# A change to a kernel

A Trainium2 kernel in raw Bass. Each change is traced through the code before it is run; then its result is given, and at the end why.

## The inputs

From the reference program:

~~~python
D_MODEL = 1024
BATCH = 1
SEQ = 512
DEPTH = 2
N_Q_HEADS = 8
N_KV_HEADS = 2
HEAD_DIM = 64
ATTN_WIDTH = N_Q_HEADS * HEAD_DIM
KV_WIDTH = N_KV_HEADS * HEAD_DIM
WINDOW = 128
ATTN_BLOCK = 128
GMLP_GROUPS = 4
GMLP_GROUP_DIM = 128
GMLP_WIDTH = GMLP_GROUPS * GMLP_GROUP_DIM
CHUNK = 128
SPLITS = (ATTN_WIDTH, KV_WIDTH, KV_WIDTH, ATTN_WIDTH,
          GMLP_WIDTH, GMLP_WIDTH, GMLP_WIDTH, D_MODEL, D_MODEL)
IN_WIDTH = sum(SPLITS)
ALPHA = (2 * DEPTH) ** 0.25
BETA = (8 * DEPTH) ** -0.25
LN_EPS = 1e-5
NSA_HEADS = 8
NSA_GROUPS = 2
NSA_HPG = NSA_HEADS // NSA_GROUPS
CMP_LEN = 32
CMP_STRIDE = 16
CMP_HIDDEN = 256
SEL_BLK = 64
N_SEL = 16
WINDOW_2 = 512
DSA_HEADS = 8
DSA_KV_RANK = 128
IDX_HEADS = 8
IDX_DIM = 64
DSA_TOPK = 256
DIFF_HEADS = 8
DIFF_DIM = 64
D_FF = 4 * D_MODEL
NUM_BUCKETS = 32
MAX_DISTANCE = 128
REL_HEADS = NSA_HEADS + DSA_HEADS
QBLK = 128
N_EVEN = (DEPTH + 1) // 2
N_ODD = DEPTH // 2
ALPHA_2 = (2 * DEPTH) ** 0.25
BETA_2 = (8 * DEPTH) ** -0.25
def setup_inputs(seed=0):
    out = dict(first_inputs(seed))
    for name, value in second_inputs(seed + 1).items():
        if name != "x":
            out[name + "_2"] = value
    return out
def setup_inputs(seed=0):
    import zlib
    import numpy as np
    out = dict(_drawn_inputs(seed))
    spreads = {}
    factors = {'b_in': 8.0,
     'attn_sinks': 8.0,
     'gmlp_ln_g': 8.0,
     'gmlp_ln_b': 8.0,
     'w_spatial': 2.811,
     'b_spatial': 8.0,
     'ada_b_2': 3.633,
     'nsa_pe_k_2': 8.0,
     'nsa_w1_k_2': 3.494,
     'nsa_w2_k_2': 3.588,
     'dsa_kv_norm_2': 8.0,
     'diff_subln_2': 8.0}
    for name, (base, spread) in spreads.items():
        noise = np.random.default_rng([zlib.crc32(name.encode()), seed]).standard_normal(out[name].shape)
        drawn = base * np.exp(spread * noise) if base else spread * noise
        out[name] = __import__('jax').numpy.asarray(drawn.astype(out[name].dtype))
    for name, factor in factors.items():
        out[name] = (out[name] * factor).astype(out[name].dtype)
    return out
~~~

## The kernel

This version passes the check below. Parts that the changes do not touch are left out, as marked.

~~~python
from contextlib import ExitStack
import math
import numpy as np
import concourse.bass as bass
from concourse import mybir
ALU = mybir.AluOpType
ACT = mybir.ActivationFunctionType
F32 = mybir.dt.float32
F32R = mybir.dt.float32r
AX_X = mybir.AxisListType.X
P = 128
S = 512
# ... lines 13 to 76 left out
class Plan:
# ... lines 78 to 100 left out
    def job(self, kind, h, l=0, m=0):
# ... lines 102 to 112 left out
        j.before = None
# ... lines 114 to 117 left out
        if j.has_pt:
# ... lines 119 to 124 left out
            elif kind in ("cmp", "sel", "win"):
# ... lines 126 to 135 left out
    def s_units(self, j):
# ... lines 137 to 139 left out
        elif j.kind == "cmp":
# ... lines 141 to 144 left out
    def t_units(self, j):
# ... lines 146 to 149 left out
        elif j.kind == "cmp":
# ... lines 151 to 291 left out
        j.before = None
# ... lines 293 to 359 left out
class Steps:
    def __init__(self, eng, sem):
        self.eng, self.sem, self.n = eng, sem, 0
    def step(self, ins):
        self.n += 1
        return ins.then_inc(self.sem, 1)
    def settle(self):
        self.eng.wait_ge(self.sem, self.n)
def two_blocks(nc, a, out):
    pl = make_plan()
    u = pl.units
    bias_rows = nc.dram_tensor("bias_rows", (16, P, TW), F32, kind="Internal").ap()
    with ExitStack() as ctx:
        def sb(name, cols):
            return ctx.enter_context(nc.sbuf_tensor(name, [P, cols], F32))
        def sem(name):
            return ctx.enter_context(nc.semaphore(name))
        cols = sb("cols", N_A + N_B + N_C)
        adac = sb("adac", 2 * 48)
        ident = sb("ident", P)
        mean_w = sb("mean_w", P)
        head_w = sb("head_w", 15)
        tril = sb("tril", P)
        negm = sb("negm", 4 * ZSLOTS)
        sums = sb("sums", 4 * ZSLOTS)
        recips = sb("recips", 4 * ZSLOTS)
        esink = sb("esink", 4 * ZSLOTS)
        sinks = sb("sinks", 2 * HEADS)
        nsinks = sb("nsinks", 2 * HEADS)
        stats = sb("stats", 4 * 6 + 4 * 2 + 4)
        cact = sb("cact", KT)
        ones = sb("ones", 1)
# ... lines 392 to 397 stand in the diff
        X0, HH0, HL0, MIX0, RAW0, W0 = 0, 4096, 8192, 12288, 16384, 24576
        REST = W0 + 2 * SPLITS * PART
        raw = at("raw", RAW0, RING * CHUNK)
        w_hi = at("w_hi", W0, SPLITS * PART, F32R)
        w_lo = at("w_lo", W0 + SPLITS * PART, SPLITS * PART, F32R)
        zarea = at("zarea", W0, 4 * 1280)
        x = at("x", X0, KT * S)
        x_lo = at("x_lo", X0, KT * S, F32R)
        hi32, hi_r = at("hi32", HH0, KT * S), at("hi_r", HH0, KT * S, F32R)
        lo32, lo_r = at("lo32", HL0, KT * S), at("lo_r", HL0, KT * S, F32R)
        mix = at("mix", MIX0, KT * S)
        rest = at("rest", REST, 21248)
        psum = ctx.enter_context(nc.psum_tensor("psum", [P, 8, 512], F32))
        def tile(t, i, n=S):
            return t[:, i * n:(i + 1) * n]
        def X(t):
            return tile(x, t)
        def H(t):
            return tile(lo32, t)
        def stat_row():
            return R(acc_at)
        def dev_row():
            return M(7)
        def HI(t):
            return tile(hi_r, t).bitcast(F32)
        def M(t):
            return tile(mix, t)
# ... lines 425 to 467 left out
        lamc = small[:, 0:4]
# ... lines 469 to 500 left out
        act_drained = sem("act_drained")
        dve_drained = sem("dve_drained")
        z_ready = sem("z_ready")
        m_ready = sem("m_ready")
        p_ready = sem("p_ready")
        sink_ready = sem("sink_ready")
        s_ready = sem("s_ready")
        pv_done = sem("pv_done")
        o_drained = sem("o_drained")
        landed = [sem(f"landed{i}") for i in range(RING)]
        part_used = sem("part_used")
        w_hi_ready = sem("w_hi_ready")
        w_lo_ready = sem("w_lo_ready")
        hi_ready = sem("hi_ready")
        op_ready = sem("op_ready")
        acc_ready = sem("acc_ready")
        const_in, x_in, rows_in = sem("const_in"), sem("x_in"), sem("rows_in")
        vec_in, tab_in = sem("vec_in"), sem("tab_in")
        e_in, r_in, uv_in, lam_sem = sem("e_in"), sem("r_in"), sem("uv_in"), sem("lam_sem")
        t_in = [sem(f"t_in{i}") for i in range(3)]
        memsets, bias_out = sem("memsets"), sem("bias_out")
        c_ready, ada_ready = sem("c_ready"), sem("ada_ready")
        ws_masked = sem("ws_masked")
        vg_gelu, vn_norm, vn_ready = sem("vg_gelu"), sem("vn_norm"), sem("vn_ready")
        uz_ready, yg_ready = sem("uz_ready"), sem("yg_ready")
        sig_ready, merged = sem("sig_ready"), sem("merged")
        res_scaled = sem("res_scaled")
# ... lines 528 to 533 stand in the diff
        bc_ready = sem("bc_ready")
        nsink_ready = sem("nsink_ready")
        std_ready, var_ready = sem("std_ready"), sem("var_ready")
# ... lines 537 to 543 stand in the diff
        sq_ready, rms_ready, sel_ready = sem("sq_ready"), sem("rms_ready"), sem("sel_ready")
        lam_ready, lam_dots = sem("lam_ready"), sem("lam_dots")
        y_out = sem("y_out")
        dve_own, pool_own = sem("dve_own"), sem("pool_own")
        drained_by = {"act": act_drained, "dve": dve_drained, "z": z_ready}
        def freed(eng, token):
            kind, n = token
            if kind == "unit":
                eng.wait_ge(psum_full, u[n].full)
            else:
                eng.wait_ge({"used": part_used, "split": w_lo_ready, "acc": acc_ready}[kind], n)
        def bcast(ap, n, off=0):
            return bass.AP(tensor=ap.tensor, offset=ap.offset + off, ap=[[0, P], [1, n]])
        def full(eng, key):
            eng.wait_ge(psum_full, u[key].full)
            return psum[:, u[key].bank, :]
        def taken(eng, key):
            eng.wait_ge(drained_by[u[key].who], u[key].drained)
        block = ctx.enter_context(nc.Block())
        ev = a["ev_w_in_2"][0]
        at1 = {"q": 0, "kv": 512, "za": 768, "u": 1280, "vg": 1792, "zg": 2304, "g": 2816}
        ate = {"iq": 1944, "dq": 1304, "nq": 0, "c": 512, "s": 768, "w": 1024}
        def pieces(name):
            kind = name[0] if isinstance(name, tuple) else name
            every, ks = slice(0, P), slice(0, KT)
            def plain(w, c0, n, kt=KT):
                return (kt, n), [(every, slice(0, kt), slice(0, n),
# ... lines 571 to 637 left out
        def part_source(view, src):
# ... lines 639 to 643 left out
            return view[:, :, c * HD:(c + 1) * HD].unsqueeze(2).to_broadcast([P, view.shape[1], 2, HD])
# ... lines 645 to 694 left out
        def _(pe):
            made = [0]
            def begin(key):
# ... lines 698 to 703 left out
                return psum[:, unit.bank, :]
# ... lines 705 to 753 left out
            def scores(j):
# ... lines 755 to 769 left out
                elif j.kind == "cmp":
# ... lines 771 to 775 left out
                else:
# ... lines 777 to 779 left out
                    elif j.kind == "dsa":
# ... lines 781 to 791 left out
            def transposes(j):
# ... lines 793 to 799 left out
                elif j.kind == "cmp":
# ... lines 801 to 811 left out
            def values(j):
# ... lines 813 to 819 left out
                bank = psum[:, 6 + j.o % 2, :]
# ... lines 821 to 829 left out
                elif j.kind == "cmp":
                    mm = nc.tensor.matmul(bank[hf, :], vct[0:NCMP, hf], pt[0:NCMP, 0:512], start=True, stop=False,
                                          skip_group_check=True)
                else:
                    for kb in range(4):
# ... lines 835 to 839 left out
                        elif j.kind == "dsa":
# ... lines 841 to 889 left out
            def average(bank, tile_, start, stop):
                return nc.tensor.matmul(psum[:, bank, :], mean_w[:, :], tile_, start=start, stop=stop,
                                        skip_group_check=True)
            def first_mean(n):
                pe.wait_ge(sum_ready, 8 * n + 3)
                average(6, M(7), True, True).then_inc(stat_full, 1)
            def early_squares(n):
                pe.wait_ge(sum_ready, 8 * n + 4)
                average(7, M(0), True, False)
                pe.wait_ge(sum_ready, 8 * n + 5)
                average(7, M(2), False, False)
            def last_stats(n):
                pe.wait_ge(sum_ready, 8 * n + 8)
                average(6, M(1), True, False)
                average(7, M(4), False, False)
# ... lines 905 to 907 left out
                average(7, M(6), False, False)
                pe.wait_ge(ln_squared, 8 * n + 8)
                average(7, M(7), False, True).then_inc(stat_full, 1)
# ... lines 911 to 1004 left out
            def mlp_pe(i, op):
                for half in range(2):
                    for t in range(16 * half, 16 * half + 16):
                        if t == 0:
                            dense_pair([("m1", i, 0), ("m1", i, 1)], [("m1", i, 0)] * 2, H_OP, op)
                        elif t > 1:
# ... lines 1011 to 1144 left out
        def _(act):
            def sqrt(out_, in_, bias):
                nc.scalar.activation(out_, in_, ACT.Sqrt, bias=bias).then_inc(std_ready, 1)
# ... lines 1148 to 1189 left out
            act.dma_start(bias_rows, bias_sb.unsqueeze(1).to_broadcast([16, P, TW])).then_inc(bias_out, 16)
# ... lines 1191 to 1207 left out
                if j.kind == "swa":
                    act.wait_ge(m_ready, j.mr)
                    spans = [(qb, (0, 128, 384, 640)[qb], 256 if qb else 128) for qb in range(4)]
                else:
                    spans = [(qb, ZOFF[qb], (qb + 1) * P) for qb in ORDER]
                for i, (qb, c, n) in enumerate(spans):
                    if j.kind != "swa":
                        act.wait_ge(z_ready, j.z0 + i + 1)
                    nc.scalar.activation(z[:, c:c + n], z[:, c:c + n], ACT.Exp, bias=stat4(negm, j, qb), scale=-1.0,
                                         accum_out=stat4(sums, j, qb)).then_inc(p_ready, 1)
                if j.kind == "swa":
                    h = HEADS * j.l + j.h
                    nc.scalar.activation(stat4(esink, j), stat4(negm, j), ACT.Exp, bias=sinks[:, h:h + 1])\
                        .then_inc(sink_ready, 1)
                if j.kind not in ("swa", "cmp") and j.t_last and j.ti + 3 < len(tables):
                    load_table(j.ti + 3)
            def drain_t(j):
                if not j.has_pt:
                    return
                pt = ptbuf(j)
                if j.pt >= 2:
                    act.wait_ge(pv_done, j.pt - 1)
                if j.kind == "cmp":
                    drain(("T", j.J, 0), pt[0:NCMP, 0:512], m=slice(0, NCMP))
                else:
                    drain(("T", j.J, 0), pt[:, 0:512])
# ... lines 1234 to 1241 stand in the diff
            def squares(n, tiles):
                for t in tiles:
                    act.wait_ge(ln_centered, 8 * n + t + 1)
                    nc.scalar.activation(M(t), X(t), ACT.Square).then_inc(ln_squared, 1)
            def offset_d(n):
# ... lines 1247 to 1259 stand in the diff
                squares(n, (6,))
                pace(key + (7,))
                squares(n, (7,))
                offset_d(n)
            def offset_tiles(n):
                c = vec_a(0, "ln_b") if n == 0 else 32 * (n - 1) + 8
                if n:
                    act.wait_ge(ccols_ready, 4 * n)
                for t in range(KT):
                    act.wait_ge(ln_scaled, 8 * n + t + 1)
                    src, b = (H(t), ccols) if n else (X(t), cols)
                    nc.scalar.activation(tile(hi_r, t), src, ACT.Identity, bias=b[:, c + t:c + t + 1])\
                        .then_inc(hi_ready, 1)
            def block_2_loads():
                for dst, src in ((kvnorm, bcast(a["dsa_kv_norm_2"], P)), (future, a["future"])):
                    act.dma_start(dst, src).then_inc(mask_in, 16)
                e_loads = [(uk_raw, a["dsa_w_uk_2"][0].rearrange("r h d -> r (h d)"))]
                for i, name in enumerate(("nsa_w2_k_2", "nsa_w2_v_2")):
                    e_loads.append((w2kv[:, 128 * i:128 * i + 128].rearrange("p (k n) -> p k n", k=2),
                                    a[name][0].rearrange("(k p) n -> p k n", p=P)))
                for dst, src in e_loads:
                    act.dma_start(dst, src).then_inc(e_in, 16)
                with nc.allow_non_contiguous_dma("positional embeddings of 16 KB"):
                    for i, name in enumerate(("nsa_pe_k_2", "nsa_pe_v_2")):
                        src = bass.AP(tensor=a[name].tensor, offset=a[name].offset, ap=[[1, P], [P, 16]])
                        act.dma_start(peT[:, 16 * i:16 * i + 16], src).then_inc(e_in, 16)
# ... lines 1286 to 1288 left out
            for l in range(DEPTH):
# ... lines 1290 to 1298 left out
                act.wait_ge(var_ready, l + 1)
                sqrt(stats[:, 32:36], stats[:, 32:36], eps[:, :])
                for t in range(4):
                    biased_tile("za", t, za[:, t * S:(t + 1) * S], ACT.Silu)
                for t in range(4):
                    biased_tile("zg", t, R(b1_zg + t * S), ACT.Silu)
                for t in range(4):
                    pace(("q", l, t))
                jobs = pl.swa[l]
                exps(jobs[0])
                exps(jobs[1])
                for s in range(8):
                    for t in range(2 * s, 2 * s + 2):
                        biased_tile("g", t, ga(t), ACT.Identity)
                    if s + 2 < 8:
                        exps(jobs[s + 2])
                    drain_t(jobs[s])
                act.wait_ge(act_drained, u[("T", jobs[7].J, 0)].drained)
                for i in range(4):
                    for v in (R(b1_ga + 2 * i * S, 2 * S), lo32[:, 2 * i * S:2 * (i + 1) * S]):
                        nc.scalar.activation(v, v, ACT.Sigmoid).then_inc(sig_ready, 1)
                if l + 1 < DEPTH:
                    taken(act, ("sp", l, 3))
                    load_rows(act, l + 1)
                for t in range(KT):
                    pace(("ba", l, t))
                    pace(("bg", l, t))
# ... lines 1326 to 1332 stand in the diff
            dense("misc", A(e_tmp + S))
            for t in range(4):
                dense(("iq", t), A(e_iq + t * S))
            act.wait_ge(var_ready, DEPTH + 1)
            sqrt(stats[:, 0:4], stats[:, 0:4], eps[:, :])
            i = 0
            for qb in range(1, 4):
                n = (qb + 1) * P
                for j in range(8):
                    if i >= 2:
                        act.wait_ge(isc_used, i - 1)
                    c = relu_at + (i % 2) * S
                    drain(("I", qb, j), mix[:, c:c + n], ACT.Relu, n=slice(0, n))
                    if qb < 3 and j % 4 == 3:
                        t = (qb - 1) * 2 + j // 4
                        dense(("dq", t), A(e_dq + t * S), scale=-HD ** -0.5)
                    i += 1
            dense("kc", A(e_kc))
            dense("vc", A(e_vc))
            act.wait_ge(act_drained, u["vc"].drained)
            for kind, at_ in enumerate((e_kc, e_vc)):
                for g in range(2):
                    dst = tile(mix, 2 * kind + g)
                    src = A(at_)[g * HD:(g + 1) * HD, :]
                    act.dma_start(dst[0:HD, :], src).then_inc(r_in, 16)
                    act.dma_start(dst[HD:P, 0:S - 1], src[:, 1:S]).then_inc(r_in, 16)
            for v_, k_, tmp, at_v, at_k in (("vs", "ks", e_tmp, e_vs, e_ks), ("vw", "kw", e_tmp + S, e_vw, e_kw)):
# ... lines 1360 to 1375 left out
            def root(key, i):
                o = full(act, key)
                nc.scalar.activation(head_rms[i], o[0:HEADS, :], ACT.Sqrt, bias=eps[0:HEADS, :])\
                    .then_inc(act_drained, 1)
            def closing(i, last_job):
# ... lines 1381 to 1383 left out
                if i == 0:
                    for t in range(4):
                        act.wait_ge(o_drained, pl.even[6 * t + 5].o + 1)
                    round_tiles(M, range(4))
            def attention(jobs):
                for j in jobs[:AHEAD]:
                    exps(j)
                for s in range(len(jobs) + 2):
                    if s + AHEAD < len(jobs):
                        exps(jobs[s + AHEAD])
                    if s < len(jobs):
                        drain_t(jobs[s])
                    if 0 <= s - 1 < len(jobs) and jobs[s - 1].kind == "diff" and jobs[s - 1].m:
                        h = jobs[s - 1].h
                        act.wait_ge(o_drained, jobs[s - 1].o + 1)
                        nc.scalar.activation(H(h), M(h), ACT.Square).then_inc(sq_ready, 1)
                    if 0 <= s - 2 < len(jobs) and jobs[s - 2].kind == "dsa":
                        h = jobs[s - 2].h
                        m = slice((h % 2) * HD, (h % 2) * HD + HD)
                        drain(("uv", h), M(4 + h // 2)[m, :], m=m)
                    if s == 14 and jobs[s].kind == "diff":
                        root("msA", 0)
                    if s == len(jobs) - 1:
                        closing(int(jobs[s].kind == "diff"), jobs[s])
            attention(pl.even)
            def mixed(i):
                if i == 0:
                    taken(act, ("uv", 7))
                    round_tiles(M, range(4, KT))
                else:
                    for t in range(KT):
                        if t == 2:
                            root("msB", 1)
# ... lines 1417 to 1423 stand in the diff
                    for t in range(16 * half, 16 * half + 16):
                        pace(("m1", i, t))
                        if t >= 8:
                            act.wait_ge(hidden_ready, 32 * i + t - 7)
                        if t == 7:
                            act.wait_ge(x_normed, 8 * (2 * i + 1) + 8)
                        drain(("m1", i, t), M(t % 8), ACT.Relu)
                    for t in range(0, 6 if half else 8, 2):
                        last = pl.part_of[("m2", i, half, t + 1)]
# ... lines 1433 to 1439 stand in the diff
                squares(n, range(3, 6))
                feed(last + 2, limit[0])
                squares(n, (6,))
                feed(last + 3, limit[0])
# ... lines 1444 to 1450 stand in the diff
            for i, at_ in ((0, o_q), (1, o_k), (2, o_v)):
                name = ("oq", "ok", "ov")[i]
                for t in range(KT):
                    if name == "ov" and t >= 2:
                        act.wait_ge(psum_full, u[("ovT", t - 2)].full)
                    dst = A(at_ + t * S) if name != "ov" else A(o_tmp + (t % 2) * S)
                    dense((name, t), dst, scale=-HD ** -0.5 if i == 0 else 1.0)
            act.wait_ge(lam_dots, 2)
            nc.scalar.activation(lamc[:, 2:4], lamc[:, 0:2], ACT.Exp).then_inc(lam_ready, 1)
            attention(pl.odd)
            mixed(1)
            mlp_act(1)
            for t in range(KT):
                act.wait_ge(ln_scaled, 8 * 5 + t + 1)
                c = vec_b(3, "ln_b", t)
                nc.scalar.activation(X(t), X(t), ACT.Identity, bias=cols[:, c:c + 1]).then_inc(x_ready, 1)
            for tt in range(NT):
                drain(("y", tt, 1), hi32[:, tt * D + S:(tt + 1) * D])
        @block.vector
        def _(dve):
            own = Steps(dve, dve_own)
            v = nc.vector
            stds = [0]
            def drain(key, dst, m=slice(0, P), n=slice(0, S)):
                o = full(dve, key)
                v.tensor_copy(dst, o[m, n]).then_inc(dve_drained, 1)
            def ada_sum(n):
# ... lines 1478 to 1481 left out
                own.step(v.tensor_scalar(acc, w[:, 0, :], cact[:, 0:1], None, ALU.mult))
                for k in range(1, KT):
                    own.settle()
                    ins = v.scalar_tensor_tensor(acc, w[:, k, :], cact[:, k:k + 1], acc, ALU.mult, ALU.add)
                    if k < KT - 1:
                        own.step(ins)
                    else:
                        ins.then_inc(acc_ready, 1)
            def ada_drain(n):
                o = full(dve, ("ada", n))
                b = N_A + 2 * n
                v.tensor_tensor(adac[:, 2 * n:2 * n + 2], o[:, 0:2], cols[:, b:b + 2], ALU.add).then_inc(dve_drained, 1)
            def modulations(i):
                taken(dve, ("ada", 24 * i + 23))
                for c in (ADA["sc1"], ADA["sc2"]):
                    one = adac[:, 48 * i + c:48 * i + c + 16]
                    v.tensor_scalar(one, one, 1.0, None, ALU.add).then_inc(ada_ready, 1)
            fed = [0]
            limit = [pl.phase[0]]
            def feed(upto):
                while fed[0] < min(upto, limit[0], len(pl.parts)):
# ... lines 1503 to 1507 left out
                    v.tensor_tensor(part_view(w_lo, q), part_source(view, src), part_view(w_hi, q).bitcast(F32),
                                    ALU.subtract).then_inc(w_lo_ready, 1)
# ... lines 1510 to 1512 left out
            def rest_tiles(i, src, dst, tiles=range(KT)):
                for t in tiles:
                    dve.wait_ge(hi_ready, 8 * i + t + 1)
                    v.tensor_tensor(tile(dst, t), src(t), HI(t), ALU.subtract).then_inc(op_ready, 1)
            def both_parts(src, hi, lo):
                own.settle()
                own.step(v.tensor_copy(hi, src))
                own.settle()
                return v.tensor_tensor(lo, src, hi.bitcast(F32), ALU.subtract)
            def biased(j):
# ... lines 1523 to 1526 left out
                if j.kind == "cmp":
# ... lines 1528 to 1531 left out
                    v.tensor_tensor(zz, o, bias, ALU.add).then_inc(z_ready, 1)
                    dve.wait_ge(z_ready, j.z)
                    own.step(v.tensor_reduce(stat4(negm, j), zz, AX_X, ALU.min))
                    own.settle()
                    own.step(v.tensor_scalar(stat4(negm, j), stat4(negm, j), 0.1 * MASKED, None, ALU.min))
                    own.settle()
                    v.tensor_tensor(zz, zz, stat4(negm, j).unsqueeze(2).to_broadcast([P, 4, NCMP]),
                                    ALU.subtract).then_inc(m_ready, 1)
                    return
                if j.kind == "swa":
                    for i in range(2):
                        o = full(dve, ("S", j.J, i))
                        c = 0
                        for qb in (2 * i, 2 * i + 1):
                            n = 256 if qb else 128
                            at = (0, 128, 384, 640)[qb]
                            v.tensor_tensor_reduce(
                                out=z[:, at:at + n], in0=o[:, c:c + n],
                                in1=alibi[:, j.h * 256 + 256 - n:(j.h + 1) * 256], scale=1.0, scalar=HUGE,
                                op0=ALU.add, op1=ALU.min, accum_out=stat4(negm, j, qb)).then_inc(z_ready, 1)
# ... lines 1552 to 1559 left out
                for i, qbs in enumerate(((0, 2), (1,), (3,))):
                    o = full(dve, ("S", j.J, i))
                    c = 0
                    for qb in qbs:
# ... lines 1564 to 1566 left out
                        if j.kind == "dsa" and qb:
                            own.step(v.tensor_tensor(zz, o[:, c:c + n], bias, ALU.add))
                            own.settle()
                            first, second = zz, selm(qb)
                        v.tensor_tensor_reduce(out=zz, in0=first, in1=second, scale=1.0, scalar=HUGE,
                                               op0=ALU.add, op1=ALU.min, accum_out=stat4(negm, j, qb))\
                            .then_inc(z_ready, 1)
                        c += n
            def normalise(j):
# ... lines 1576 to 1578 left out
                if j.kind == "swa":
                    dve.wait_ge(sink_ready, HEADS * j.l + pl.swa[j.l].index(j) + 1)
                    own.step(v.tensor_tensor(den, den, stat4(esink, j), ALU.add))
                else:
                    if j.kind == "cmp":
                        own.step(v.tensor_reduce(den, cmp, AX_X, ALU.add))
                        own.settle()
                    own.step(v.tensor_scalar(den, den, 1e-30, None, ALU.max))
                own.settle()
                own.step(v.reciprocal(r, den))
                own.settle()
                if j.kind == "diff" and j.m:
                    own.step(v.tensor_scalar(r, r, small[:, 6:7], None, ALU.mult))
                    own.settle()
                elif j.kind in ("cmp", "sel", "win"):
# ... lines 1594 to 1596 left out
                    own.step(v.tensor_tensor(r, r, g, ALU.mult))
                    own.settle()
                if j.kind == "cmp":
                    v.tensor_tensor(cmp, cmp, r.unsqueeze(2).to_broadcast([P, 4, NCMP]), ALU.mult)\
# ... lines 1601 to 1608 left out
                for qb, c, n in spans:
                    zz, rr = z[:, c:c + n], stat4(recips, j, qb)
                    if j.kind == "diff" and j.m:
                        z0 = zbuf(pl.jobs[j.J - 1])[:, c:c + n]
                        v.scalar_tensor_tensor(zz, zz, rr, z0, ALU.mult, ALU.add).then_inc(s_ready, 1)
# ... lines 1614 to 1621 left out
            def outputs(j):
# ... lines 1623 to 1625 left out
                bank = psum[:, 6 + j.o % 2, :]
# ... lines 1627 to 1632 left out
                elif j.kind == "win":
                    v.tensor_copy(M(j.h % 4), bank).then_inc(o_drained, 1)
                elif j.kind == "dsa":
# ... lines 1636 to 1638 left out
                else:
                    v.tensor_copy(M(j.h), bank).then_inc(o_drained, 1)
            def invert(key, i):
                taken(dve, key)
                v.reciprocal(head_rms[i], head_rms[i]).then_inc(rms_ready, 1)
            def head_norm(h):
                o = full(dve, ("rb", h))
                v.scalar_tensor_tensor(M(h), M(h), small[:, 7:8], o, ALU.mult, ALU.mult).then_inc(dve_drained, 1)
            def attention(jobs):
                biased(jobs[0])
                for i in range(1, AHEAD):
                    biased(jobs[i])
                    normalise(jobs[i - 1])
                for s in range(len(jobs) + 2):
                    if s + AHEAD < len(jobs):
                        biased(jobs[s + AHEAD])
                    if s + AHEAD - 1 < len(jobs):
                        normalise(jobs[s + AHEAD - 1])
                    if s < len(jobs):
                        drain_t(jobs[s])
                    if 0 <= s - 1 < len(jobs):
                        outputs(jobs[s - 1])
                    if jobs[0].kind == "diff":
                        if s == 14:
                            invert("msA", 0)
                        if s in (15, 16):
                            for h in range(3 * (s - 15), 3 * (s - 15) + 3):
                                head_norm(h)
            def centre(n, tiles):
                dve.wait_ge(mean_copied, n + 1)
                for t in tiles:
                    v.tensor_tensor(X(t), X(t), stat_row(), ALU.subtract).then_inc(ln_centered, 1)
# ... lines 1671 to 1684 stand in the diff
                    gain, off = cols, vec_b(3, "ln_g")
                else:
                    dve.wait_ge(ccols_ready, 4 * n)
                    gain, off, b = ccols, 32 * (n - 1), (ccols, 32 * (n - 1) + 8)
                dst = H if 0 < n < 5 else X
                for t in range(KT + 1):
# ... lines 1691 to 1696 stand in the diff
                        i = 8 * (operand_at[0]) + t
                        dve.wait_ge(hi_ready, i)
                        v.scalar_tensor_tensor(tile(operand_at[1], t - 1), dst(t - 1),
                                               b[0][:, b[1] + t - 1:b[1] + t], HI(t - 1),
                                               ALU.add, ALU.subtract).then_inc(op_ready, 1)
            for k in range(1, KT, 2):
                drain(("xT", k), X(k))
            feed(1)
            rest_tiles(0, X, x_lo)
            feed(SPLITS)
            for i, (c, n) in enumerate(((0, N_A), (N_A, N_B), (N_A + N_B, N_C))):
                drain(("vec", i), cols[:, c:c + n], n=slice(0, n))
            dve.wait_ge(const_in, 48)
            v.tensor_scalar(nsinks[:, :], sinks[:, :], -1.0, None, ALU.mult).then_inc(nsink_ready, 1)
            dve.wait_ge(nsink_ready, 1)
            dve.wait_ge(c_ready, 1)
            for l in range(DEPTH):
                next_ada = [ADAS * l]
                def one_sum():
                    if next_ada[0] < ADAS * (l + 1):
                        ada_sum(next_ada[0])
                        next_ada[0] += 1
                        return next_ada[0] - 1
                    return None
                def two(name, c, act=None):
                    n = one_sum()
# ... lines 1723 to 1734 left out
                v.tensor_tensor(ws3, ws3, tril[:, :].unsqueeze(1).to_broadcast([P, 4, P]), ALU.mult)\
# ... lines 1736 to 1744 left out
                for tt in range(NT):
                    own.step(v.bn_stats(bn[:, tt, :], R(b1_vn + tt * S)))
                own.settle()
                for tt in range(NT):
                    own.step(v.bn_aggr(mv[:, tt, :], bn[:, tt, :]))
                own.settle()
# ... lines 1751 to 1756 left out
                stds[0] += 1
                dve.wait_ge(std_ready, stds[0])
                own.step(v.reciprocal(rs, rs))
                own.settle()
                for tt in range(NT):
                    v.tensor_scalar(R(b1_vn + tt * S), R(b1_vn + tt * S), mv[:, tt, 0:1], rs[:, tt:tt + 1],
                                    ALU.subtract, ALU.mult).then_inc(vn_norm, 1)
# ... lines 1764 to 1768 left out
                def query(t):
# ... lines 1770 to 1773 left out
                    v.tensor_scalar(R(b1_q + t * S), o, cols[:, c:c + 1], -HD ** -0.5, ALU.add, ALU.mult)\
# ... lines 1775 to 1777 left out
                for g in range(4):
                    o = full(dve, ("sp", l, g))
                    tmp = R(b1_z + (g % 2) * S)
                    bs = bs_row[:, g * P:(g + 1) * P].unsqueeze(1).to_broadcast([P, 4, P])
                    v.tensor_tensor(tmp.rearrange("p (b t) -> p b t", b=4), o.rearrange("p (b t) -> p b t", b=4),
                                    bs, ALU.add).then_inc(dve_drained, 1)
# ... lines 1784 to 1786 left out
                    own.step(v.tensor_tensor(zg, zg, tmp, ALU.mult))
# ... lines 1788 to 1802 left out
                for t in range(KT):
# ... lines 1804 to 1811 left out
                    own.step(v.tensor_tensor(ga(t), ga(t), ga(8 + t), ALU.add))
# ... lines 1813 to 1816 left out
                for t in range(KT):
# ... lines 1818 to 1820 left out
                    v.tensor_tensor(X(t), X(t), o, ALU.add).then_inc(dve_drained, 1)
# ... lines 1822 to 1832 left out
            for tt in range(NT):
                own.step(v.tensor_tensor_reduce(out=R(PT_AT + 1200, P), in0=A(e_ckv + tt * P, P),
                                                in1=A(e_ckv + tt * P, P), scale=1.0, scalar=0.0, op0=ALU.mult,
                                                op1=ALU.add, accum_out=stats[:, tt:tt + 1]))
                own.settle()
# ... lines 1838 to 1846 left out
            stds[0] += 1
            dve.wait_ge(std_ready, stds[0])
            own.step(v.reciprocal(stats[:, 0:4], stats[:, 0:4]))
            own.settle()
# ... lines 1851 to 1856 left out
            for qb in range(1, 4):
                n = (qb + 1) * P
                for j in range(8):
# ... lines 1860 to 1865 left out
                    else:
                        dve.wait_ge(isc_used, i)
                        v.scalar_tensor_tensor(work(qb), relu, w, work(qb), ALU.mult, ALU.add).then_inc(isc_used, 1)
# ... lines 1869 to 1873 left out
                v.tensor_tensor(diag, diag, future, ALU.add).then_inc(future_used, 1)
            dve.wait_ge(future_used, 3)
            ahead = ["kc", "vc", "vs", "ks", "vw", "kw", "ukT"] + [("nq", t) for t in range(4)]
            def windows():
# ... lines 1878 to 1880 left out
                for kind in range(2):
                    c = rp_at + kind * 992
                    rp = mix[:, c:c + 992].rearrange("p (j g n) -> p j g n", j=16, g=2)
                    for g in range(2):
                        src = tile(mix, 2 * kind + g).rearrange("p (n r) -> p r n", r=16)
                        for half in range(2):
                            pe_ = peT[:, 16 * kind + 8 * half:16 * kind + 8 * half + 8]
                            v.tensor_tensor(rp[:, 8 * half:8 * half + 8, g, :], src[:, 0:16:2, half:half + NCMP],
                                            pe_.unsqueeze(2).to_broadcast([P, 8, NCMP]), ALU.add).then_inc(rp_ready, 1)
# ... lines 1890 to 1894 left out
            for r in range(TOPK // 8):
                own.settle()
                for qb in range(1, 4):
                    own.step(v.max(m8[:, 8 * qb - 8:8 * qb], work(qb)))
                own.settle()
                for qb in range(1, 4):
                    own.step(v.match_replace(work(qb), m8[:, 8 * qb - 8:8 * qb], work(qb), -HUGE))
# ... lines 1902 to 1905 left out
            own.settle()
# ... lines 1907 to 1916 left out
            def residual(key, n, gate, first, norm=None):
                for t in range(KT):
# ... lines 1919 to 1925 left out
                    elif t % 2 == 0:
# ... lines 1927 to 1935 left out
                    v.scalar_tensor_tensor(X(t), o, adac[:, gate + t:gate + t + 1], X(t), ALU.mult, ALU.add)\
# ... lines 1937 to 1948 left out
            def mlp_dve(i):
                for half in range(2):
                    for t in range(16):
# ... lines 1952 to 1955 left out
                        h = M(t % 8)
                        own.step(v.tensor_tensor(h, h, h, ALU.mult))
# ... lines 1958 to 1968 left out
            rest_tiles(3, M, lo_r)
# ... lines 1970 to 1980 left out
            for i in range(2):
                v.tensor_tensor_reduce(out=lam_tmp[:, i * HD:(i + 1) * HD],
                                       in0=lam_in[:, 2 * i * HD:(2 * i + 1) * HD],
                                       in1=lam_in[:, (2 * i + 1) * HD:(2 * i + 2) * HD], scale=1.0, scalar=0.0,
                                       op0=ALU.mult, op1=ALU.add, accum_out=lamc[:, i:i + 1]).then_inc(lam_dots, 1)
            v.tensor_copy(sel.rearrange("p (h m) -> p h m", h=HEADS),
                          ident[0:HEADS, 0:HEADS].unsqueeze(2).to_broadcast([HEADS, HEADS, P])).then_inc(sel_ready, 1)
            c = vec_b(0, "subln")
            own.step(v.tensor_scalar(small[:, 7:8], cols[:, c:c + 1], 1.0 - LAMBDA_INIT, None, ALU.mult))
            own.settle()
            dve.wait_ge(lam_ready, 1)
            own.step(v.tensor_tensor(small[:, 6:7], lamc[:, 3:4], lamc[:, 2:3], ALU.subtract))
            own.settle()
            own.step(v.tensor_scalar(small[:, 6:7], small[:, 6:7], -LAMBDA_INIT, None, ALU.add))
            own.settle()
# ... lines 1996 to 1998 left out
            rest_tiles(6, M, lo_r, range(2))
            invert("msB", 1)
            rest_tiles(6, M, lo_r, range(2, 6))
            head_norm(6)
            head_norm(7)
            rest_tiles(6, M, lo_r, range(6, 8))
            residual(("mo", 1), 4, 48 + ADA["g1"], True, 4)
            layer_norm(4, (7, lo_r))
            mlp_dve(1)
            for tt in range(NT):
                drain(("y", tt, 0), hi32[:, tt * D:tt * D + S])
        @block.gpsimd
        def _(pool):
            g = nc.gpsimd
            def norm_sums(n, key):
                def add(dst, x0, x1, after):
                    if after:
                        pool.wait_ge(sum_ready, after)
                    g.tensor_tensor(dst, x0, x1, ALU.add).then_inc(sum_ready, 1)
                for t in range(4):
                    taken(pool, key + (t,))
                    if t:
                        add(M(7), X(0) if t == 1 else M(7), X(t), 8 * n + t - 1)
                pool.wait_ge(ln_squared, 8 * n + 2)
                add(M(0), M(0), M(1), None)
                pool.wait_ge(ln_squared, 8 * n + 4)
                add(M(2), M(2), M(3), None)
                pool.wait_ge(ln_centered, 8 * n + 6)
                add(M(1), X(4), X(5), 8 * n + 4)
                pool.wait_ge(ln_squared, 8 * n + 6)
# ... lines 2029 to 2034 stand in the diff
            def prescale(n):
                c = 32 * (n - 1) + 16
                for t in range(KT):
                    pool.wait_ge(ln_scaled, 8 * n + t + 1)
                    g.tensor_tensor(X(t), X(t), dev_row(), ALU.mult).then_inc(x_normed, 1)
                for t in range(KT):
                    pool.wait_ge(x_normed, 8 * (n - 1) + t + 1)
                    g.tensor_scalar(X(t), X(t), ccols[:, c + t:c + t + 1], ccols[:, c + 8 + t:c + 9 + t],
                                    ALU.mult, ALU.add).then_inc(res_scaled, 1)
            def column_products(n):
                i, j = divmod(n - 1, 2)
                gain, offset = (vec_a(1, "ln_g"), vec_a(1, "ln_b")) if n == 1 else (vec_b(n - 2, "ln_g"), vec_b(n - 2, "ln_b"))
                gain, offset = cols[:, gain:gain + 8], cols[:, offset:offset + 8]
                sc, sh = (48 * i + ADA[k] for k in (("sc1", "sh1") if j == 0 else ("sc2", "sh2")))
                c = 32 * (n - 1)
                scale, shift = adac[:, sc:sc + 8], adac[:, sh:sh + 8]
                pool.wait_ge(ada_ready, 2 * i + 2)
                g.tensor_tensor(ccols[:, c:c + 8], gain, scale, ALU.mult).then_inc(ccols_ready, 1)
                g.tensor_tensor(ccols[:, c + 8:c + 16], offset, scale, ALU.mult).then_inc(pool_own, 1)
                pool.wait_ge(pool_own, 8 + n)
# ... lines 2055 to 2060 stand in the diff
            g.memset(ones[:, :], 1.0).then_inc(memsets, 1)
            pool.wait_ge(memsets, 4)
            g.memset(mix[BUCKETS:BUCKETS + 1, 384:400], -MASKED).then_inc(memsets, 1)
            pool.wait_ge(memsets, 5)
            g.memset(head_w[:, 7:8], 1.0 / P).then_inc(memsets, 1)
            for l in range(DEPTH):
                for tt in range(NT):
                    vn = R(b1_vn + tt * S)
                    pool.wait_ge(vn_norm, 4 * l + tt + 1)
                    g.tensor_tensor(vn, vn, lng_row, ALU.mult).then_inc(pool_own, 1)
                for tt in range(NT):
                    vn = R(b1_vn + tt * S)
                    pool.wait_ge(pool_own, 4 * l + tt + 1)
                    g.tensor_tensor(vn, vn, lnb_row, ALU.add).then_inc(vn_ready, 1)
                for t in range(4):
                    taken(pool, ("zg", l, t))
                    zg = R(b1_zg + t * S)
                    g.tensor_tensor(zg, zg, ug[:, t * S:(t + 1) * S], ALU.mult).then_inc(uz_ready, 1)
                pool.wait_ge(psum_full, u[("g", l, 15)].full)
                for t in range(KT):
                    g.tensor_tensor(X(t), tile(x_lo, t).bitcast(F32), HI(t), ALU.add).then_inc(x_whole, 1)
                for t in range(KT):
                    c = vec_a(l, "b_out", t)
                    pool.wait_ge(x_whole, 8 * l + t + 1)
                    g.tensor_scalar(X(t), X(t), ALPHA, cols[:, c:c + 1], ALU.mult, ALU.add).then_inc(res_scaled, 1)
                if l == 1:
                    column_products(1)
# ... lines 2088 to 2128 left out
~~~

## The check

Each version is built for the chip and then run in the instruction-level simulator with its race detector on. The run must end, and the outputs must be finite and agree with the reference within bounds. A version can fail by a data race, a semaphore race, a deadlock, NaN or inf, wrong values, a read of memory that it has not written, or a refusal by the build. The simulator fills memory that was never written with NaN and refuses most reads of bytes that still belong to an earlier tile.

## Change 1, to the kernel above

~~~diff
--- before.py
+++ after.py
@@ -392,6 +392,7 @@
         ccols = sb("ccols", 4 * 32)
         small = sb("small", 8)
         eps = sb("eps", 1)
+        minus_half = sb("minus_half", 1)
         base = -(-nc.sbuf_base // 64) * 64
         def at(name, off, n, dt=F32):
             return nc.alloc_sbuf_tensor_at(name, [P, n], dt, offset=base + 4 * off)
@@ -528,6 +529,8 @@
         ln_centered, ln_squared, stat_full = sem("ln_centered"), sem("ln_squared"), sem("stat_full")
         ln_scaled, x_ready = sem("ln_scaled"), sem("x_ready")
         sum_ready = sem("sum_ready")
+        half_set = sem("half_set")
+        dev_ready = sem("dev_ready")
         mean_copied = sem("mean_copied")
         d_squared, d_copied = sem("d_squared"), sem("d_copied")
         var_taken, ln_shifted, x_normed = sem("var_taken"), sem("ln_shifted"), sem("x_normed")
@@ -537,7 +540,6 @@
         lat_done, relu_ready, isc_used = sem("lat_done"), sem("relu_ready"), sem("isc_used")
         future_used, iw_ready, gates_ready = sem("future_used"), sem("iw_ready"), sem("gates_ready")
         mask_in, x_whole = sem("mask_in"), sem("x_whole")
-        warm = sem("warm")
         ya_ready, ccols_ready = sem("ya_ready"), sem("ccols_ready")
         selm_ready, rp_ready = sem("selm_ready"), sem("rp_ready")
         hidden_ready = sem("hidden_ready")
@@ -1234,8 +1236,6 @@
                     if j.kind != "swa":
                         drain(("T", j.J, 1), pt[:, 512:896], n=slice(0, 384))
                         drain(("T", j.J, 2), pt[:, 896:1280], n=slice(0, 384))
-            def warm_up():
-                nc.scalar.activation(small[:, 4:5], eps[:, :], ACT.Sqrt).then_inc(warm, 1)
             def mean_copy(n):
                 act.wait_ge(stat_full, 3 * n + 1)
                 nc.scalar.activation(stat_row(), psum[:, 6, :], ACT.Copy, scale=2.0).then_inc(mean_copied, 1)
@@ -1247,13 +1247,9 @@
                 act.wait_ge(stat_full, 3 * n + 2)
                 nc.scalar.activation(M(3), psum[:, 6, :], ACT.Square).then_inc(d_squared, 1)
                 nc.scalar.activation(stat_row(), psum[:, 6, :], ACT.Copy).then_inc(d_copied, 1)
-            def deviation(n):
-                act.wait_ge(var_taken, n + 1)
-                sqrt(dev_row(), dev_row(), eps[:, :])
             def last_dense(key, n):
                 for t in range(6):
                     pace(key + (t,))
-                warm_up()
                 mean_copy(n)
                 squares(n, range(6))
                 pace(key + (6,))
@@ -1326,7 +1322,6 @@
                 last_dense(("out", l), l)
                 if l == 1:
                     block_2_loads()
-                deviation(l)
                 offset_tiles(l)
             dense("lat", A(e_tmp))
             dense("ik", A(e_ik))
@@ -1417,7 +1412,6 @@
                         taken(act, ("rb", t))
                         round_tiles(M, (t,))
                 last_dense(("mo", i), 2 + 2 * i)
-                deviation(2 + 2 * i)
                 offset_tiles(2 + 2 * i)
             def mlp_act(i):
                 for half in range(2):
@@ -1433,7 +1427,6 @@
                         for q in range(last - 3, last + 1):
                             feed(q + 1 + SPLITS, limit[0])
                 n, last = 3 + 2 * i, pl.part_of[("m2", i, 1, 7)]
-                warm_up()
                 mean_copy(n)
                 squares(n, range(3))
                 feed(last + 1, limit[0])
@@ -1444,7 +1437,6 @@
                 squares(n, (7,))
                 offset_d(n)
                 feed(last + 4, limit[0])
-                deviation(n)
             mixed(0)
             mlp_act(0)
             offset_tiles(3)
@@ -1671,14 +1663,12 @@
             def layer_norm(n, operand_at=None):
                 dve.wait_ge(d_squared, n + 1)
                 dve.wait_ge(stat_full, 3 * n + 3)
-                v.tensor_tensor(dev_row(), psum[:, 7, :], M(3), ALU.subtract).then_inc(var_taken, 1)
+                v.scalar_tensor_tensor(dev_row(), psum[:, 7, :], eps[:, :], M(3), ALU.add, ALU.subtract)\
+                    .then_inc(var_taken, 1)
                 dve.wait_ge(d_copied, n + 1)
                 for t in (6, 7):
                     own.step(v.tensor_tensor(X(t), X(t), stat_row(), ALU.subtract))
-                stds[0] += 1
-                dve.wait_ge(std_ready, stds[0])
-                own.step(v.reciprocal(dev_row(), dev_row()))
-                own.settle()
+                dve.wait_ge(dev_ready, n + 1)
                 if n == 0:
                     gain, off, b = cols, vec_a(0, "ln_g"), (cols, vec_a(0, "ln_b"))
                 elif n == 5:
@@ -1691,6 +1681,8 @@
                     if t < KT:
                         if t < 6:
                             dve.wait_ge(ln_shifted, 6 * n + t + 1)
+                        elif t == 6:
+                            own.settle()
                         v.scalar_tensor_tensor(dst(t), X(t), gain[:, off + t:off + t + 1], dev_row(),
                                                ALU.mult, ALU.mult).then_inc(ln_scaled, 1)
                     if n < 5 and t:
@@ -2029,6 +2021,9 @@
                 add(M(4), M(4), M(5), None)
                 pool.wait_ge(ln_centered, 8 * n + 7)
                 add(M(1), M(1), X(6), 8 * n + 6)
+                pool.wait_ge(var_taken, n + 1)
+                g.tensor_tensor(dev_row(), dev_row(), minus_half[:, :].to_broadcast([P, S]), ALU.pow)\
+                    .then_inc(dev_ready, 1)
                 pool.wait_ge(d_copied, n + 1)
                 for t in range(6):
                     g.tensor_tensor(X(t), X(t), stat_row(), ALU.subtract).then_inc(ln_shifted, 1)
@@ -2055,6 +2050,8 @@
                 g.tensor_tensor(ccols[:, c + 8:c + 16], ccols[:, c + 8:c + 16], shift, ALU.add).then_inc(ccols_ready, 1)
                 g.tensor_scalar(ccols[:, c + 16:c + 24], gain, ALPHA, None, ALU.mult).then_inc(ccols_ready, 1)
                 g.tensor_scalar(ccols[:, c + 24:c + 32], offset, ALPHA, None, ALU.mult).then_inc(ccols_ready, 1)
+            g.memset(minus_half[:, :], -0.5).then_inc(half_set, 1)
+            pool.wait_ge(half_set, 1)
             g.memset(mean_w[:, :], 1.0 / D).then_inc(memsets, 1)
             g.memset(head_w[:, :], 0.0).then_inc(memsets, 1)
             g.memset(eps[:, :], EPS).then_inc(memsets, 1)
~~~

### Trace

1. Hunks in order.
 - Hunk 1: new SBUF tensor `minus_half`, one column.
 - Hunks 2 and 3: new semaphores `half_set` and `dev_ready`; `warm` removed.
 - Hunk 4: `warm_up` (ACT Sqrt into `small[:, 4:5]`) removed.
 - Hunks 5 to 8, 10: `deviation` (ACT wait on `var_taken`, Sqrt of `dev_row()`) and its calls removed, with the `warm_up` calls.
 - Hunk 9: the `warm_up` call in `mlp_act` removed.
 - Hunk 11: DVE `layer_norm` computes `psum[:, 7, :] + eps - M(3)` into `dev_row()` = `M(7)`, drops reciprocal and `std_ready`, waits `dev_ready`.
 - Hunk 12: `own.settle()` moves to t == 6.
 - Hunk 13: Pool raises `dev_row()` to the power -0.5 in place, between the last sum and the shifts.
 - Hunk 14: Pool memset of `minus_half`, with a wait.

2. `minus_half`. `g.memset(minus_half[:, :], -0.5).then_inc(half_set, 1)` is followed by `pool.wait_ge(half_set, 1)`. Only Pool reads it, and the wait precedes all later Pool work. `half_set` has one increment and one wait. `memsets` keeps its counts: the new memset uses another semaphore, so `pool.wait_ge(memsets, 4)` still counts mean_w, head_w, eps and ones.

3. Space. The column adds 4 bytes; `base` rounds up to 64, so growth is at most 64 bytes. The total cannot be formed because `SPLITS*PART` and the N_ widths are unprinted. Semaphores grow by one net.

4. `std_ready` numbering. Could DVE now wait on the wrong count? ACT calls to `sqrt` that remain: one per layer l (two) and one at `var_ready` DEPTH+1, so values 1, 2, 3. DVE: `stds[0] += 1` in the gMLP norm for l = 0, 1 and once in the latent norm, so 1, 2, 3. Both sides lost one per layer norm, six each. They match.

5. Does Pool wait for something that needs Pool? Sums for n = 0: t = 1, 2, 3 give 3; M(0) 4; M(2) 5; M(1) = X(4)+X(5) 6; M(4) 7; `add(M(1), M(1), X(6), 8 * n + 6)` 8. The pow's wait stands after the eighth. `var_taken` n+1 needs `d_squared` n+1, which needs `stat_full` 3n+2, and `stat_full` 3n+3. PE's `last_stats` waits `sum_ready` 8n+8, already issued, and `ln_squared` 8n+8, from ACT. ACT's eighth square needs `ln_centered`, from DVE's `centre`, and that needs `mean_copied`. None needs `ln_shifted`, the first thing Pool does after the pow. Lines 905 to 907 are left out, but the `stat_full` counts fit. For n = 5 the values are 48 sums and var_taken 6; the shape is unchanged. No cycle appears.

6. DVE waits `d_copied` before the X(6), X(7) subtractions, then `dev_ready` n+1. `d_copied` is ACT work after `d_squared`, independent of Pool's pow and shifts. Then `ln_shifted` 6n+t+1 follows from Pool after the pow. With n = 0: dev_ready 1, ln_shifted 1 to 6. The chain is acyclic.

7. `dev_row()` as `M(7)`. Its earlier contents are the square of X(7), read by `average(7, M(7), False, True).then_inc(stat_full, 1)`, which is 3n+3. DVE writes after waiting for that. Pool reads and writes after `var_taken`. DVE's scale reads after `dev_ready`. `prescale` on Pool reads it after `ln_scaled`, which follows `dev_ready`. The Trainium skill says consecutive Pool instructions do not synchronise the cores and asks for a wait when another core's partitions are read; here partitions match, and the ln_scaled wait stands between anyway. The next overwrite, the drain of m1 tile 7, waits `x_normed` 8*(2i+1)+8; the DVE scaling reads precede x_normed through ln_scaled. Closed.

8. `eps` on DVE is a moved read. Who orders it? Pool memsets it before `pool.wait_ge(memsets, 4)`, and every Pool `sum_ready` comes after that wait; `sum_ready` leads to stat_full and to DVE. The write therefore precedes the read through a chain of waits.

9. Operand legality and value. `scalar_tensor_tensor(dev_row(), psum[:, 7, :], eps[:, :], M(3), ALU.add, ALU.subtract)` has one PSUM tensor, one SBUF tensor and a pointer scalar, all from partition 0. The skill allows one PSUM input for VectorE. The value is E[d^2] + eps - (mean d)^2, then power -0.5: the same as 1/sqrt(var + eps). M(3) was written by ACT's Square before `d_squared`. Bank 7 is read after stat_full 3n+3, as before, so no new collision in time.
 The pow is on Pool with SBUF operands only, so the rule against PSUM holds; `minus_half[:, :].to_broadcast([P, S])` keeps dim 0 and gives a zero step on the free dim. Whether Pool accepts `ALU.pow` in a tensor_tensor, the Trainium skill does not say; nothing printed refuses it. The argument is a variance plus eps, hence positive, so no NaN follows.

10. Deferred settle. The reciprocal's settle also covered X(6), X(7). Now tiles 0 to 5 are scaled without it; they read Pool-shifted tiles, ordered by `ln_shifted`. At t = 6 `own.settle()` waits for all own steps, both subtractions included, before X(6) is read; t = 7 follows the same wait. At t = 6 the second instruction concerns t-1 = 5, and t = 7 and 8 use `hi_ready`. No own step lies inside the loop. Tile 6 and 7 reads are covered.

11. What did ACT lose? The `var_taken` wait and its ordering before `offset_tiles`. That function waits `ln_scaled` 8n+t+1, which DVE raises after var_taken and dev_ready, so it is stronger. `mlp_act` drains into M(0..6) come from m1 PSUM, whose matmuls need operands written by layer_norm after M(3) was read; M(7) is held by x_normed. The scaling's writes of H or X under DVE were gated by std_ready; now dev_ready, and ACT's reads of X for squares precede stat_full 3n+3, with stat_row writes before d_copied.

12. `small[:, 4:5]` had the warm-up as its visible writer; the printed readers take columns 0:4, 6:7 and 7:8. No reader is orphaned among printed lines.

13. Weighing: counts, orders and values all close. The riskiest new access is Pool's in-place pow on `M(7)`, closed by `pool.wait_ge(var_taken, n + 1)` before it and `dve.wait_ge(dev_ready, n + 1)` after. The residue is the builder's view of pow on Pool. The forecast is that the version passes.

Verdict before the run: it passes the check (chance of passing: 82 in 100).

### Result

The version passed the check.

## Why change 1 passed

A near version failed with a data race:

~~~text
RaceCondition: Single-core race (core 0)
READ(x_53) without proper synchronization with prior op WRITE(x_53) which is DVE instruction #2503, but this READ is only synchronized with DVE instructions through #2502.
Prior Instruction I-17739 : DVE TensorTensor wait:S[d_copied]>=6 out=[dt.float32@x_53_set+3072:[[4096, 128], [1, 512]]] in=[dt.float32@x_53_set+3072:[[4096, 128], [1, 512]], dt.float32@rest_60_set+20480:[[21248, 128], [1, 512]]] op=AluOpType.subtract  update:S[dve_own]++1
[cut]
~~~

From that version to this one:

~~~diff
--- before.py
+++ after.py
@@ -1682,4 +1682,6 @@
                         if t < 6:
                             dve.wait_ge(ln_shifted, 6 * n + t + 1)
+                        elif t == 6:
+                            own.settle()
                         v.scalar_tensor_tensor(dst(t), X(t), gain[:, off + t:off + t + 1], dev_row(),
                                                ALU.mult, ALU.mult).then_inc(ln_scaled, 1)
~~~

The change removes the reciprocal and its `own.settle()` from `layer_norm`. That settle also covered the two steps `own.step(v.tensor_tensor(X(t), X(t), stat_row(), ALU.subtract))` for t = 6 and 7, which no `ln_shifted` count covers, because Pool shifts only tiles 0 to 5. The new `dve.wait_ge(dev_ready, n + 1)` does not cover them either: Pool raises it after `var_taken`, which DVE increments before those subtractions.

What keeps the order for n = 5 is `elif t == 6:` with `own.settle()`, before the scaling reads X(6). No own step is issued in between, so the same wait serves X(7).

The near version differs only by those two lines. Its message names a DVE TensorTensor subtract at `x_53_set+3072`, which is tile 6 (6 × 512), with `d_copied` >= 6, so n = 5, and an unsynchronised read of it. The reader's line is cut; it is likely the scaling of X(6). The rule comes from the message and from the Trainium skill's Vector engine page: program order on DVE does not make a read after a write safe.

The Pool power is ordered by `var_taken` before it and `dev_ready` after it, and the pass shows that the build accepts `ALU.pow` there.

On a chip. No chip run of this version is shown, and a pass in the simulator leaves that open.

The trace in hindsight. The forecast was right. Step 10 decided it: it found that the removed settle had covered X(6) and X(7), and that the one at t == 6 now does.

Step 4's counts hold: `std_ready` reaches 3 on both sides, six fewer each. Step 5's eight sums per norm hold too, although lines 905 to 907 are left out.

False, step 1: the diff has 13 hunks, not 14. The `warm_up` call in `mlp_act` goes in hunk 8 and the last `deviation` call in hunk 9, so `layer_norm`, the settle, the Pool power and the memset are hunks 10 to 13.

Too wide, step 7: the drain of m1 tile 7 is the next overwrite of `M(7)` only after norms 2 and 4, which an MLP follows; the step does not trace the next writer after the other norms.

The result settles the doubt in step 9 over Pool's pow, and the space total left open in step 3.

To carry over. When a DVE instruction and its self-wait are removed, list every earlier DVE read and write that the wait also covered, and find the wait or explicit drain that now stands before each later read or overwrite that conflicts with one of them.
